# A change to a kernel

A Trainium2 kernel in raw Bass. Each change is traced through the code before it is run; then its result is given, and at the end why.

## The inputs

From the reference program:

~~~python
D_MODEL = 1024
BATCH = 1
SEQ = 256
DEPTH = 2
DEC_BATCH = 8
DEC_SEQ = 4
PAST_LEN = 2048
PAGE_SIZE = 128
N_MIXERS = 2
N_CONV_LAYERS = (DEPTH + N_MIXERS - 1) // N_MIXERS
N_RET_LAYERS = DEPTH // N_MIXERS
CONV_DIM = D_MODEL
CONV_WIDTH = 3
RET_HEADS = 4
RET_DK = D_MODEL // RET_HEADS
RET_DV = 2 * RET_DK
RET_CHUNK = 128
ROPE_BASE = 10000.0
N_MEM = 256
XA_HEADS = 4
XA_DIM = D_MODEL // XA_HEADS
XA_WIDTH = XA_HEADS * XA_DIM
N_GROUPS = 4
EXPERTS_PER_GROUP = 8
N_EXPERTS = N_GROUPS * EXPERTS_PER_GROUP
TOP_K_IN_GROUP = 2
EXPERT_FF = 256
EPS = 1e-6
CONV_MIX_W = 3 * CONV_DIM
CONV_IN = CONV_MIX_W + XA_WIDTH
CONV_OUT_IN = CONV_DIM + XA_WIDTH
RET_MIX_W = 2 * RET_HEADS * RET_DK + 2 * RET_HEADS * RET_DV
RET_IN = RET_MIX_W + XA_WIDTH
RET_OUT_IN = RET_HEADS * RET_DV + XA_WIDTH
kernel_name = 'hybrid_conv_retention_hmoe_step'
_drawn_inputs = setup_inputs
def setup_inputs(seed: int = 0) -> dict:
    key = jax.random.key(seed)
    ks = jax.random.split(key, 24)
    f32 = jnp.float32
    def nrm(k, shape, scale):
        return jax.random.normal(k, shape, f32) * scale
    return {
        'x_prompt': nrm(ks[0], (BATCH, SEQ, D_MODEL), 1.0),
        'x_sample': nrm(ks[1], (DEC_BATCH, DEC_SEQ, D_MODEL), 1.0),
        'state_conv': nrm(ks[2], (N_CONV_LAYERS, DEC_BATCH, CONV_WIDTH - 1, CONV_DIM), 1.0),
        'state_ret': nrm(ks[3], (N_RET_LAYERS, DEC_BATCH, RET_HEADS, RET_DK, RET_DV), 0.25),
        'cache_mem_k': nrm(ks[4], (DEPTH, DEC_BATCH, N_MEM, XA_HEADS, XA_DIM), 1.0),
        'cache_mem_v': nrm(ks[5], (DEPTH, DEC_BATCH, N_MEM, XA_HEADS, XA_DIM), 1.0),
        'mem_prompt': nrm(ks[6], (BATCH, N_MEM, D_MODEL), 1.0),
        'norm_mix': 1.0 + nrm(ks[7], (DEPTH, D_MODEL), 0.02),
        'norm_ffn': 1.0 + nrm(ks[8], (DEPTH, D_MODEL), 0.02),
        'mem_norm': 1.0 + nrm(ks[9], (DEPTH, D_MODEL), 0.02),
        'w_mem_kv': nrm(ks[10], (DEPTH, D_MODEL, 2 * XA_WIDTH), D_MODEL ** -0.5),
        'conv_w_in': nrm(ks[11], (N_CONV_LAYERS, D_MODEL, CONV_IN), D_MODEL ** -0.5),
        'conv_w': nrm(ks[12], (N_CONV_LAYERS, CONV_WIDTH, CONV_DIM), CONV_WIDTH ** -0.5),
        'conv_w_out': nrm(ks[13], (N_CONV_LAYERS, CONV_OUT_IN, D_MODEL), CONV_OUT_IN ** -0.5),
        'ret_w_in': nrm(ks[14], (N_RET_LAYERS, D_MODEL, RET_IN), D_MODEL ** -0.5),
        'ret_gn': 1.0 + nrm(ks[15], (N_RET_LAYERS, RET_HEADS * RET_DV), 0.02),
        'ret_w_out': nrm(ks[16], (N_RET_LAYERS, RET_OUT_IN, D_MODEL), RET_OUT_IN ** -0.5),
        'moe_w_group': nrm(ks[17], (DEPTH, D_MODEL, N_GROUPS), D_MODEL ** -0.5),
        'moe_w_router': nrm(ks[18], (DEPTH, D_MODEL, N_EXPERTS), D_MODEL ** -0.5),
        'moe_w_gate_up': nrm(ks[19], (DEPTH, N_EXPERTS, D_MODEL, 2 * EXPERT_FF), D_MODEL ** -0.5),
        'moe_w_down': nrm(ks[20], (DEPTH, N_EXPERTS, EXPERT_FF, D_MODEL), EXPERT_FF ** -0.5),
        'final_norm': 1.0 + nrm(ks[21], (D_MODEL,), 0.02),
    }
def setup_inputs(seed=0):
    import zlib
    import numpy as np
    out = dict(_drawn_inputs(seed))
    spreads = {}
    factors = {'mem_norm': 2.768, 'ret_gn': 3.099, 'final_norm': 2.752}
    for name, (base, spread) in spreads.items():
        noise = np.random.default_rng([zlib.crc32(name.encode()), seed]).standard_normal(out[name].shape)
        drawn = base * np.exp(spread * noise) if base else spread * noise
        out[name] = __import__('jax').numpy.asarray(drawn.astype(out[name].dtype))
    for name, factor in factors.items():
        out[name] = (out[name] * factor).astype(out[name].dtype)
    return out
~~~

## The kernel

This version passes the check below. Parts that the changes do not touch are left out, as marked.

~~~python
from contextlib import ExitStack
import numpy as np
import concourse.bass as bass
from concourse import mybir
F32 = mybir.dt.float32
I32 = mybir.dt.int32
U32 = mybir.dt.uint32
ALU = mybir.AluOpType
ACT = mybir.ActivationFunctionType
AX = mybir.AxisListType
P = 128
D = 1024
KD = D // P
TP, NB, NS = 256, 8, 4
TD = NB * NS
T = TP + TD
PAST = 2048
NM = 256
H = 4
DV = 512
FF = 256
NE, NG = 32, 4
EPG = NE // NG
EPS = 1e-6
SLOT = 4096
R = 7
SPILL = 6
FILL = 1
CAP = 32
PASSES = -(-T // CAP)
PK = 4
PACKS = NE // PK
SPILL_PE = {"picked": 1, "turned": 2, "gate_up": 3, "gates_turned": 4, "act_turned": 5, "rows": 6}
SPILL_DVE = {"began": 1, "selected": 2, "gated": 3, "x_out": 7, "xt_out": 9, "gates_out": 10, "silu": 11, "act": 12,
             "actT_out": 13, "rows_out": 15, "added": 23}
STEP_PE, STEP_DVE = 14, 22
FIRST = ((0, 2), (2, 4), (4, 8))
PIECE = (0, 0, 1, 1, 2, 2, 2, 2)
BIG = 3.0e38
BLK = [(0, 128), (128, 128), (256, 32)]
# ... lines 41 to 47 stand in the diff
        out += [("gu", (l, i, c)) for c in range(4)]
        if l == 0 and i in MEMORY_IN:
            out.append(("kv1", MEMORY_IN[i]))
        out += [("dn", (l, i, n)) for n in range(2)]
    return out
HOLD = 3
RIN_BLOCKS = (2, 3, 5, 6, 8, 9, 11, 12)
SEQ_B = ([("rin", 0)]
         + [x for h in range(H) for x in [("rin", 3 * h + c) for c in (1, 2, 3)] + [("st", 2 * h + f) for f in range(2)]]
         + [("rin", 13)]
         + [("kc1", c) for c in range(4)] + [("vc1", c) for c in range(4)] + [("rout", c) for c in range(6)])
SEQ = SEQ_A + pack_sequence(0) + SEQ_B + pack_sequence(1)
EXTRA = {("gu", (0, 1, 1)): 0, ("gu", (0, 1, 2)): 4, ("gu", (1, 1, 1)): 1, ("gu", (1, 1, 2)): 2, ("gu", (1, 1, 3)): 3,
         ("gu", (0, 0, 3)): 5, ("gu", (1, 0, 3)): 6,
         ("dn", (1, 2, 1)): 8, ("gu", (1, 3, 0)): 9, ("dn", (0, 2, 1)): 10,
         ("dn", (0, 2, 0)): 11}
PARTS_AHEAD_OF = {("dn", (0, 0, 0)): ((("gu", (0, 1, 2)), 0), (("gu", (0, 0, 3)), 0)),
                  ("gu", (0, 1, 0)): ((("gu", (0, 1, 1)), 0), (("gu", (0, 1, 1)), 1)),
                  ("gu", (0, 1, 3)): ((("gu", (0, 0, 3)), 1), (("gu", (0, 1, 2)), 1)),
                  ("kv1", 0): ((("gu", (0, 0, 3)), 2), (("gu", (0, 1, 1)), 2)),
                  ("gu", (0, 3, 0)): ((("dn", (0, 2, 1)), 0), (("dn", (0, 2, 1)), 1),
                                      (("dn", (0, 2, 0)), 0), (("dn", (0, 2, 0)), 1)),
                  ("gu", (1, 0, 0)): ((("gu", (1, 1, 1)), 0), (("gu", (1, 1, 1)), 1), (("gu", (1, 0, 3)), 0),
                                      (("gu", (1, 1, 3)), 0), (("gu", (1, 1, 3)), 1)),
                  ("dn", (1, 1, 0)): ((("gu", (1, 1, 2)), 0), (("gu", (1, 0, 3)), 1)),
                  ("dn", (1, 1, 1)): ((("gu", (1, 0, 3)), 2), (("gu", (1, 0, 3)), 3), (("gu", (1, 0, 3)), 4)),
                  ("gu", (1, 3, 1)): ((("dn", (1, 2, 1)), 0), (("gu", (1, 3, 0)), 0))}
BY_HALVES = {("gu", (0, 1, 3)): 0, ("dn", (1, 1, 0)): 1}
HELD_BEFORE = {("dn", (1, 2, 1)): ("gu", (1, 1, 1)), ("gu", (1, 3, 0)): ("gu", (1, 1, 2)),
               ("dn", (0, 2, 1)): ("gu", (0, 1, 1)), ("dn", (0, 2, 0)): ("gu", (0, 1, 2))}
SPLIT = ("gu", (1, 2, 0))
RING = [name for name in SEQ if name not in EXTRA]
for held in range(HOLD + 1):
    RING.insert(RING.index(("rin", 0)) + 1 + R * held, ("held", held))
AT = {name: n for n, name in enumerate(RING)}
LOADS = {name: sum(1 for m in range(n % R, n + 1, R) if RING[m][0] != "held") for n, name in enumerate(RING)}
SPILL_AT = {("dn", (l, PACKS - 1, 1)): l for l in range(2)}
def constant_columns():
    cols = [("ident", P), ("ones", P), ("tri", P), ("cos", T), ("sin", T),
            ("decay", H * 2 * P), ("dmask", TD), ("inner", H * NS), ("tail", 2 * H), ("kvm", 2 * H), ("fold", P),
            ("neghalf", 3), ("thr", PASSES - 1), ("slots", CAP)]
    at, out = 0, {}
    for n, w in cols:
        out[n] = (at, w)
        at += w
    return out, at
def parameter_columns():
    cols = [("mix0", 8), ("mix1", 8), ("ffn0", 8), ("ffn1", 8), ("mem0", 8), ("mem1", 8), ("final", 8),
            ("gn", 16), ("cw", 24), ("eps", 1)]
    at, out = 0, {}
    for n, w in cols:
        out[n] = (at, w)
        at += w
    return out, at
CC, NCC = constant_columns()
PC, NPC = parameter_columns()
def build(nc, a):
    with ExitStack() as ctx:
# ... lines 106 to 108 left out
        def S(name):
            if name not in sems:
                sems[name] = ctx.enter_context(nc.semaphore(name))
            return sems[name]
# ... lines 113 to 126 left out
        def ar(off, n):
            return arena[:, off:off + n]
        def v3(ap, k):
            return ap.rearrange("p (k t) -> p k t", k=k)
        def v4(ap, o, k):
            return ap.rearrange("p (o k n) -> p o k n", o=o, k=k)
        HM1, KTO, VO, SQO, CATO, PHO, QMO = 0, 2048, 4096, 6144, 8448, 15360, 18688
# ... lines 134 to 142 left out
        qx = v3(ar(PHO, 8 * T), 8)
# ... lines 144 to 151 left out
        kept = v3(ar(PHO + 2752, T), 2)
        u_sb = v3(ar(PHO + 2752 + T, T), 2)
# ... lines 154 to 156 left out
        second_w = [v3(ring[:, held + 8 * T + 1024:held + 8 * T + 1536], 4), v3(ar(SQO + 1760, 512), 4)]
        zr = v3(ar(PHO, 4 * T), 4)
        kept_r, u_r, rot2 = v3(ar(PHO + 4 * T, T), 2), v3(ar(PHO + 5 * T, T), 2), ar(PHO + 6 * T, T)
        full = [ar(SQO + 576 + 306 * i, 306) for i in range(2)]
        yc = [ar(SQO + 1188 + 288 * i, T) for i in range(2)]
        stc = v3(ar(PHO + 2304, 128), 8)
        cvp = v3(ar(PHO + 2432, 16), 8)
        cvs = v3(ar(PHO + 2448, 128), 8)
        Pm = [hT_[:, 256 * i:256 * i + 256] for i in range(2)]
        PT = [v3(hT_[:, 512 + 512 * i:1024 + 512 * i], 2) for i in range(2)]
        od = hT_[:, 1536:1792]
        mx, nb_, rs, rr = (small[:, 9 * i:9 * i + 9] for i in range(4))
        qTh, kTh = v3(ar(PHO, 576), 2), v3(ar(PHO + 576, 576), 2)
        vtok = v3(ar(PHO + 2304, 1024), 2)
        s1, on = v3(ar(HM1, 1024), 2), v3(ar(HM1 + 1024, 1024), 2)
        ktail, ST = v3(ar(SQO, 512), 2), ar(SQO + 512, 384)
        rot = ar(SQO + 896, 288)
        dec = CATO + 16 * T
        early = v3(ar(CATO + 2048, KD * T), KD)
        cosr, sinr = ar(SQO + 1184, T), ar(SQO + 1472, T)
        vdec, odec, ocr = ar(dec, 512), ar(dec + 512, 512), ar(dec + 1024, 512)
        kvar = [ar(dec + 1536 + 256 * i, 256) for i in range(2)]
        STd = ar(dec + 2048, TD)
        th = [ar(SQO + 1184 + 288 * i, T) for i in range(2)]
        bn6, mv, gv = small[:, 36:48], small[:, 48:52], small[:, 52:56]
        idle = small[0:1, 62:63]
        nrm = ar(PHO + 2752, 576)
        ms, rstd = nrm[:, 0:288], nrm[:, 288:576]
        ro = [PHO]
        def rt(n, dt=F32):
            x = ar(ro[0], n)
            ro[0] += n
# ... lines 189 to 202 stand in the diff
        cmx, cgt, npf = rt(1), rt(PASSES - 1), rt(1)
        rk = v3(rt(3 * NE), 3)
        router = rt(576)
        wr_sb, lpart = router[:, 0:288], router[:, 288:576]
        ms3, rstd3 = rt(3), rt(3)
        npass = small[:, 60:62].bitcast(I32)
        ROUTE = 1728
        assert ro[0] <= PHO + ROUTE and PHO + ROUTE + 3072 <= 20992
        XGO = CATO + 2048 + SLOT
        htok_ = v3(ar(PHO + ROUTE, 2048), 2)
        htok = [htok_[:, b, :] for b in range(2)]
        htok3 = ar(PHO + ROUTE + 2048, 256)
        yo_, xg_ = [ar(CATO + o, 1024) for o in (2048, 4096)], [ar(CATO + o, 1024) for o in (3072, 5120)]
        onehot = ar(SQO, 3 * P).rearrange("p (b c s) -> p b c s", b=3, c=PK)
        gated = ar(SQO + 384, 3 * P).rearrange("p (b c s) -> p b c s", b=3, c=PK)
        onehot_m, gated_m = v3(ar(SQO, 3 * P), 3), v3(ar(SQO + 384, 3 * P), 3)
        act_, tg = ar(SQO + 768, FF), ar(SQO + 1024, FF)
        actT = v3(ar(SQO + 1280, FF), 2)
        GT = ar(SQO + (KD - 1) * T, T)
        xgT = v3(ar(XGO, 1024), KD)
        xgT_x, xg_x = v3(ar(HM1, 1024), KD), ar(HM1 + 1024, 1024)
        def slot(s):
            return ring[:, s * SLOT:(s + 1) * SLOT]
        def landed(eng, name):
            n = AT[name]
            eng.wait_ge(S(f"landed{n % R}"), 16 * LOADS[name])
            return slot(n % R)
        def beside(name):
            half, waves = SLOT // 2, CC["cos"][0]
            return {0: (ar(CATO, half), ar(CATO + 4608, 1536), ar(CATO + 4096, 512)),
                    1: (ar(KTO, half), ar(VO, half)),
# ... lines 234 to 236 left out
                    5: (ar(PHO + ROUTE + 2304, 1536), ar(KTO + 1024, 1024), ar(SQO + 768, 1536)),
# ... lines 238 to 243 left out
        def first_half():
            waves = CC["cos"][0]
            return ar(PHO + ROUTE + 2304, 1536), cst[:, waves + 1088:waves + 1600]
# ... lines 247 to 272 left out
        def wait_used(eng, name):
            k, c = name
            if k in ("gu", "dn"):
                l, i, part = c
                eng.wait_ge(S("gu_sum" if k == "gu" else "y_sum"), (4 if k == "gu" else 2) * (PACKS * l + i) + part + 1)
                return
            sem, v = {"kv0": ("kv_sum", 2 * (c + 1)), "kv1": ("kv_sum", 8 + 2 * (c + 1)),
# ... lines 280 to 299 left out
            return c % 2 == 0 and c + 2 < OUT_CHUNKS[i]
        def out_order(i):
            order = [("t3", 0), ("t1", 0), ("t2", 0), ("t4", 0)]
            for c in range(OUT_CHUNKS[i] - 1):
                for what in OUT_STEPS:
                    order.append((what, c))
                    if what in BESIDE and turns_next(i, c):
                        order.append((BESIDE[what], c // 2 + 1))
            return order + [("tile", o) for o in range(4, KD)]
        OUT_ORDER = [{key: n + 1 for n, key in enumerate(out_order(i))} for i in range(2)]
        RIN_FIRST = CIN_MIXED + len(OUT_ORDER[0])
        OUT_FIRST = (CIN_MIXED, RIN_FIRST + 4 + 5 * len(RIN_BLOCKS))
        def out_mixed(i, what, c):
            return OUT_FIRST[i] + OUT_ORDER[i][(what, c)]
        def tile_done(i, o):
            if o >= 4:
                return out_mixed(i, "tile", o)
            return out_mixed(i, "x21" if o < 2 else "x12", OUT_CHUNKS[i] - 2)
        def projected(i, c, p):
            return (0, 7 * 3 + 4, 7 * 3 + 4 + 7 * 5 + 4)[i] + 7 * c + p
        OUT_PRODUCT = {"p7": 1, "p1": 2, "p2": 3, "p6": 4, "p5": 5, "p4": 6, "p3": 7}
        def out_summed(i, what, c):
            return (0, 3 * 3 + 5 * len(RIN_BLOCKS))[i] + 3 * c + {"s3": 1, "s1": 2, "s4": 3}[what]
        def out_kept(i, c):
            return (CIN_KEPT, CIN_KEPT + 3 + 3 * len(RIN_BLOCKS))[i] + c + 1
        def out_quarter(i, c, q):
            return v4(slot(AT[(("cout", "rout")[i], c)] % R)[:, q * quarter:(q + 1) * quarter], 2, 4)
        def out_turned(i, b):
            at = ((CATO + 16 * T, KTO), (SQO, PHO + ROUTE, CATO))[i][b]
            return [v3(ar(at + 2 * T * n, 2 * T), 4) for n in range(4)]
        def out_banks():
            return [v3(bank[b][:, 0:T], 2) for b in (3, 2, 1, 4)]
# ... lines 332 to 338 stand in the diff
            return RIN_FIRST + 4 + 5 * RIN_BLOCKS.index(c) + ("c11", "u3", "c22", "c21", "c12").index(what) + 1
        def rin_kept(what, c):
            return CIN_KEPT + 3 + 3 * RIN_BLOCKS.index(c) + ("p1", "u2", "p5").index(what) + 1
        def rin_summed(what, c):
            return 3 * 3 + 5 * RIN_BLOCKS.index(c) + {"s3": 1, "s2": 3, "s1": 4, "s4": 5}[what]
        def rin_quarter(c, q):
            w = slot(AT[("rin", c)] % R)[:, q * quarter:(q + 1) * quarter]
            return [v3(w[:, 512 * o:512 * o + 512], 4) for o in range(2)]
        def rin_whole(c, q):
            return slot(AT[("rin", c)] % R)[:, q * quarter:(q + 1) * quarter]
        def quad_banks(h):
            return bank[4:8] if h == H - 1 else bank[0:4]
        def block_banks(c):
            return [v3(bank[b][:, 0:T], 2) for b in ((0, 1, 7, 4) if c % 3 == 2 else (0, 1, 2, 3))]
        def cin_quarter(c, q):
            return v4(slot(AT[("cin", c)] % R)[:, q * quarter:(q + 1) * quarter], 2, 4)
        def cin_banks(c):
            return [v3(bank[4 * (c % 2) + n][:, 0:T], 2) for n in range(4)]
        @block.sync
        def _(sp):
            sp.dma_start(par[:, :], a["par"]).then_inc(S("par_in"), 16)
            half = SLOT // 2
            for q, (k0, k1) in enumerate(FIRST):
                sp.dma_start(memT[:, k0:k1, :], a["memT"][:, k0:k1, :]).then_inc(S(f"mem_in{q}"), 16)
                sp.dma_start(slot(0)[:, 256 * k0:256 * k1], a["wkv"][0][:, 256 * k0:256 * k1]) \
                  .then_inc(S(f"first_keys{q}"), 16)
            sp.dma_start(cst[:, 0:2 * P], a["cst"][:, 0:2 * P]).then_inc(S("ones_in"), 16)
            def source(name):
                k, c = name
                if k in ("kv0", "kv1"):
                    return a["wkv"][4 * int(k[2]) + c]
                if k in ("kc0", "kc1", "vc0", "vc1"):
                    return a[k[0] + "c"][4 * int(k[2]) + c]
                if k in ("gu", "dn"):
                    l, i, part = c
                    return a[k][((4 if k == "gu" else 2) * (PACKS * l + i)) + part]
                return a[k][c]
            def spill(L):
                sp.wait_ge(S(f"npass{L}"), 1)
                more = sp.value_load(npass[0:1, L:L + 1], min_val=0, max_val=PASSES - 1)
                with sp.If(more > 0):
                    sp.wait_ge(S("y_added"), KD * PACKS * (L + 1))
                    with sp.Fori(0, more) as p:
                        with sp.Fori(0, PACKS) as i:
                            sp.wait_ge(S(f"spill_dve{L}"), p * (STEP_DVE * PACKS) + i * STEP_DVE + SPILL_DVE["began"])
                            for j in range(SPILL):
                                src = a["gu"][bass.ds(i * 4 + (L * 4 * PACKS + j), 1)] if j < 4 else \
                                    a["dn"][bass.ds(i * 2 + (L * 2 * PACKS + j - 4), 1)]
# ... lines 387 to 435 left out
            for name in RING:
                for other, part in PARTS_AHEAD_OF.get(name, ()):
                    load_part(other, part)
                if name == ("gu", (1, 0, 0)):
# ... lines 440 to 470 left out
        def _(pe):
# ... lines 472 to 648 left out
            def partial_logits(i, k):
# ... lines 650 to 653 left out
                pe.matmul(bank[6][0:NG + NE, 0:T], wr[:, k, :], xT[:, k, :], start=(k == 0), stop=(k == KD - 2),
# ... lines 655 to 678 left out
            def partial_sums(i):
                E = NG + NE
# ... lines 681 to 687 left out
            def last_sums(i):
                E, k = NG + NE, KD - 1
# ... lines 690 to 698 left out
            def route(i):
                for _ in range(FILL):
# ... lines 701 to 719 left out
            def picked_decode():
                for m in range(4):
                    r = slice(32 * m, 32 * m + 32)
                    pe.matmul(bank[X_BANKS[m]][:, 0:256], onehot_m[r, 2, :], htok3[r, :], start=True, stop=False,
                              skip_group_check=True)
            def picked_prompt(m):
                for b in range(2):
                    mm = pe.matmul(bank[X_BANKS[m]][:, 0:256], onehot_m[:, b, :], htok[b][:, m * 256:(m + 1) * 256],
                                   start=False, stop=(b == 1), skip_group_check=True)
                return mm
            def gate_up_landed(L, i, c):
                name = ("gu", (L, i, c))
# ... lines 732 to 740 left out
            def down_landed(L, i, n):
                name = ("dn", (L, i, n))
# ... lines 743 to 762 left out
                        mm = pe.matmul(out if n == 0 else v3(out, 2), actT[:, f, 32 * e:32 * e + 32],
                                       wv[2 * e + f] if n == 0 else wv[:, 2 * e + f], start=(f == 0), stop=(f == 1),
                                       skip_group_check=True)
                return mm
            def down_quarter(s, w):
                wv = w.rearrange("p (s e f n) -> p s e f n", s=2, e=PK, f=2)
                for f in range(2):
                    for e in range(PK):
                        mm = pe.matmul(bank[6 - s][32 * e:32 * e + 32, 0:256], actT[:, f, 32 * e:32 * e + 32],
                                       wv[:, s, e, f, :], start=(f == 0), stop=(f == 1), skip_group_check=True)
                return mm
            def turn_gates():
                for b, (t0, n) in enumerate(BLK):
                    mm = pe.transpose(bank[7][:, t0:t0 + n], gated_m[0:n, b, :], C("ident", n)[:, 0:n])
                return mm
            def turn_act():
                for f in range(2):
                    mm = pe.transpose(bank[3][:, f * P:(f + 1) * P], act_[:, f * P:(f + 1) * P], C("ident"))
                return mm
            def turn_picked(n, src):
                for k in range(4):
                    mm = pe.transpose(bank[n][:, k * P:(k + 1) * P], src[:, (4 * n + k) * P:(4 * n + k + 1) * P],
                                      C("ident"))
                return mm
            def spread(L, o, b):
                return pe.matmul(bank[b][:, 0:T], yo_[L][:, o * P:(o + 1) * P], GT, start=True, stop=True)
            def experts(L):
                def pick(i):
                    pe.wait_ge(S("selected"), PACKS * L + i + 1)
                    if i >= 2:
                        pe.wait_ge(S("y_out_a"), PACKS * L + i - 1)
                        pe.wait_ge(S("y_out_d"), PACKS * L + i - 1)
# ... lines 795 to 805 stand in the diff
                        if o == 0:
                            pe.wait_ge(S("y_out_a"), PACKS * L + i + 1)
                        if o == 0 and i:
                            pe.wait_ge(S("y_added"), KD * PACKS * L + KD * i)
                        if o == 4:
                            pe.wait_ge(S("y_out_d"), PACKS * L + i + 1)
                        if o == 6 and L == 1 and i == PACKS - 1:
                            pe.wait_ge(S("y_out_a"), 2 * PACKS + 1)
                        if o == 1 and i != PACKS - 2:
                            pe.wait_ge(S("actT_out"), PACKS * L + min(i + 2, PACKS))
                        if o >= 3:
                            pe.wait_ge(S("y_added"), KD * PACKS * L + KD * i + o - 2)
                        spread(L, o, SPREAD[i == PACKS - 2][o % 3]).then_inc(S("spread"), 1)
                def last_quarters():
                    i = PACKS - 1
                    pe.wait_ge(S("last_half"), 16)
                    down_quarter(0, slot(AT[RING[-1]] % R)).then_inc(S("y_sum"), 1)
                    down_quarter(1, landed(pe, RING[-1])).then_inc(S("y_sum"), 1)
                    combine(i, (4, 5))
                    pe.wait_ge(S("squares_added"), 6)
                    final_sums((0,), "squared", KD * NORM["final"])
# ... lines 827 to 834 stand in the diff
                        more = pe.value_load(npass[0:1, L:L + 1], min_val=0, max_val=PASSES - 1)
                    if i >= 2:
                        pe.wait_ge(S("y_added"), KD * PACKS * L + KD * (i - 1))
                    for c in range(4):
                        if c < 2:
                            pe.wait_ge(S("xt_out_a"), 4 * (PACKS * L + i) + 2 * c + 2)
                        if c == 2:
                            pe.wait_ge(S("xt_out_d"), PACKS * L + i + 1)
                        if c == 2 and i == PACKS - 1:
                            combine(i - 1, range(0, 5))
# ... lines 845 to 850 stand in the diff
                        pick(i + 1)
                    if i == 0:
                        pe.wait_ge(S(f"npass{L}"), 1)
                    if L == 0 and i in MEMORY_IN:
                        j = 2 * MEMORY_IN[i]
                        if j:
                            pe.wait_ge(S("kv1_out"), j)
                        memory_kv(1, j)
                        memory_kv(1, j + 1)
                    pe.wait_ge(S("gated"), PACKS * L + i + 1)
                    if i:
                        pe.wait_ge(S("gt_out"), PACKS * L + i)
                    turn_gates().then_inc(S("gt_turned"), 1)
                    if L == 0 and i in MEMORY_IN:
                        pe.wait_ge(S("kv1_out"), 2 * MEMORY_IN[i] + 2)
                    pe.wait_ge(S("act_ready"), PACKS * L + i + 1)
                    turn_act().then_inc(S("act_turned"), 1)
                    if i and i < PACKS - 1:
                        combine(i - 1)
                    if i + 1 < PACKS:
                        turn_x(i + 1)
                    pe.wait_ge(S("actT_out"), PACKS * L + i + 1)
                    for n in range(2):
                        if i == PACKS - 1 and L == 1 and n == 1:
                            last_quarters()
                            break
                        down_half(n, down_landed(L, i, n)).then_inc(S("y_sum"), 1)
                        if i == PACKS - 1:
                            combine(i, range(4 * n, 4 * n + 4))
                with pe.If(more > 0):
                    pe.wait_ge(S("y_added"), KD * PACKS * L + KD * PACKS)
                    with pe.Fori(0, more) as p:
                        with pe.Fori(0, PACKS) as i:
                            it = p * PACKS + i
                            pe.wait_ge(S(f"spill_dve{L}"), it * STEP_DVE + SPILL_DVE["selected"])
                            picked_decode()
                            for m in range(4):
                                mm = picked_prompt(m)
                            mm.then_inc(S(f"spill_pe{L}"), 1)
                            pe.wait_ge(S(f"spill_dve{L}"), it * STEP_DVE + SPILL_DVE["x_out"])
                            turn_picked(0, xg_x)
                            turn_picked(1, xg_x).then_inc(S(f"spill_pe{L}"), 1)
# ... lines 893 to 1181 left out
        def _(act):
# ... lines 1183 to 1202 left out
            def keep_out(i):
                top, side, third, fifth = out_banks()
                for c in range(OUT_CHUNKS[i] - 1):
# ... lines 1206 to 1208 left out
                    act.activation(out_u[i], top, ACT.Copy).then_inc(S("kept"), 1)
            def residual_squares(i):
                keep_out(i)
                for k in range(KD):
                    if k:
                        rows_out(i, k - 1)
                    if k == KD - 1:
                        act.wait_ge(S("partial"), (KD - 1) * (i + 1))
                        act.activation(lpart[0:NG + NE, :], bank[6][0:NG + NE, 0:T], ACT.Copy) \
# ... lines 1218 to 1284 left out
            def route(i):
# ... lines 1286 to 1294 left out
                for b in range(3):
                    act.activation(g4[:, b, :], lg4[:, b, :], ACT.Exp, bias=ng[:, b:b + 1],
                                   scale=rstd3[:, b:b + 1], accum_out=gs[:, b:b + 1]).then_inc(S("gate_exps"), 1)
                act.wait_ge(S("gate_maxima"), 2 * i + 2)
                for b in range(3):
                    act.activation(e8[:, b, :], em8[:, b, :], ACT.Exp, bias=ne[:, b:b + 1],
                                   scale=rstd3[:, b:b + 1], accum_out=es[:, b:b + 1]).then_inc(S("gate_exps"), 1)
            def experts(L):
                xg, yo = xg_[L], yo_[L]
                def picked_out(i):
                    for m in (0, 2):
                        act.wait_ge(S("x_picked"), 4 * PACKS * L + 4 * i + m + 1)
                        act.activation(xg[:, m * 256:(m + 1) * 256], bank[X_BANKS[m]][:, 0:256], ACT.Copy) \
                           .then_inc(S("xg_out_a"), 1)
                def turned_out(i):
                    act.wait_ge(S("xg_turned"), 2 * PACKS * L + 2 * i + 1)
                    for k in range(4):
                        act.activation(xgT[:, k, :], bank[0][:, k * P:(k + 1) * P], ACT.Copy,
                                       scale=G(f"ffn{L}")[:, k:k + 1]).then_inc(S("xt_out_a"), 1)
                picked_out(0)
                turned_out(0)
                for i in range(PACKS):
# ... lines 1317 to 1321 left out
                    if i + 1 < PACKS:
                        picked_out(i + 1)
                    if L == 0 and i in MEMORY_IN:
                        memory_ahead(2 * MEMORY_IN[i], 2 * MEMORY_IN[i] + 1)
# ... lines 1326 to 1329 left out
                    if i + 1 < PACKS:
                        turned_out(i + 1)
# ... lines 1332 to 1435 left out
        def _(dve):
# ... lines 1437 to 1535 left out
            def residual(i):
                V_(dve.memset(lg4, 0.0))
                top, side, third, fifth = out_banks()
                for c in range(OUT_CHUNKS[i] - 1):
# ... lines 1540 to 1557 left out
                    dve.tensor_tensor(out_u[i], out_u[i], third, ALU.add).then_inc(S("mixing"), 1)
                    dve.wait_ge(S("mixing"), out_mixed(i, "w", c))
                    dve.tensor_tensor(both, both, out_u[i].unsqueeze(2).to_broadcast([P, 2, 2, half_t]), ALU.add) \
# ... lines 1561 to 1581 left out
                       .then_inc(S("mixing"), 1)
                    for k in {4: (1,), 5: (2, 3), 6: (4, 5, 6), 7: ()}[o]:
                        add_square(f"ffn{i}", T, k)
            def route(i):
                dve.wait_ge(S("logits"), i + 1)
                V_(dve.tensor_reduce(gmax, rlg, AX.X, ALU.max))
                V_(dve.tensor_tensor(pen, rlg, gmax.unsqueeze(2).to_broadcast([P, 3, NG]), ALU.is_equal))
                V_(dve.scalar_tensor_tensor(out=pen, in0=C("slots")[:, 0:NG].unsqueeze(1).to_broadcast([P, 3, NG]),
                                            scalar=-float(NE + 1), in1=pen, op0=ALU.add, op1=ALU.mult))
                V_(dve.tensor_reduce(gf, pen, AX.X, ALU.min))
                V_(dve.tensor_tensor(pen, pen, gf.unsqueeze(2).to_broadcast([P, 3, NG]), ALU.not_equal))
                V_(dve.scalar_tensor_tensor(out=lem, in0=pen.unsqueeze(3).to_broadcast([P, 3, NG, EPG]), scalar=-BIG,
                                            in1=rle.rearrange("p b (g e) -> p b g e", g=NG),
                                            op0=ALU.mult, op1=ALU.add))
                lemf = lem.rearrange("p b g e -> p b (g e)")
                for b in range(3):
                    dve.max(em8[:, b, :], lemf[:, b, :]).then_inc(S("top"), 1)
                for b in range(3):
                    dve.wait_ge(S("top"), 3 * i + b + 1)
                    ins = dve.max_index(ei8[:, b, :], em8[:, b, :], lemf[:, b, :])
                V_(ins)
                V_(dve.tensor_scalar(ef, ei8[:, :, 0:2], 1.0, None, ALU.add))
                V_(dve.tensor_tensor(oh, C("slots").unsqueeze(1).unsqueeze(1).to_broadcast([P, 3, 2, NE]),
                                     ef.unsqueeze(3).to_broadcast([P, 3, 2, NE]), ALU.is_equal))
                dve.tensor_tensor(M, oh[:, :, 0, :], oh[:, :, 1, :], ALU.add).then_inc(S("chosen"), 1)
                dve.tensor_copy(lg4[:, 0:2, :], rlg[:, 0:2, :])
                dve.tensor_copy(lg4[0:TD, 2, :], rlg[0:TD, 2, :]).then_inc(S("chosen"), 1)
                dve.wait_ge(S("chosen"), 2 * i + 1)
                dve.wait_ge(S("ranks"), i + 1)
                ranks = v3(bank[5][:, 0:4 * NE], 4)
                dve.scalar_tensor_tensor(out=rk[:, 0:2, :], in0=ranks[:, 0:2, :], scalar=1.0, in1=M[:, 0:2, :],
                                         op0=ALU.add, op1=ALU.mult)
                V_(dve.tensor_copy(M[:, 2, :], ranks[:, 3, :]))
                V_(dve.scalar_tensor_tensor(out=rk[:, 2, :], in0=ranks[:, 2, :], scalar=1.0, in1=M[:, 2, :],
                                            op0=ALU.add, op1=ALU.mult))
            def gates_known(i):
                dve.wait_ge(S("rstd_tok"), i + 1)
                dve.scalar_tensor_tensor(out=ng, in0=gmax, scalar=-1.0, in1=rstd3, op0=ALU.mult, op1=ALU.mult) \
                   .then_inc(S("gate_maxima"), 1)
                dve.scalar_tensor_tensor(out=ne, in0=em8[:, :, 0], scalar=-1.0, in1=rstd3, op0=ALU.mult, op1=ALU.mult) \
                   .then_inc(S("gate_maxima"), 1)
                dve.wait_ge(S("gate_exps"), 6 * i + 6)
                V_(dve.reciprocal(es, es))
                V_(dve.tensor_tensor(pe2, e8[:, :, 0:2], es.unsqueeze(2).to_broadcast([P, 3, 2]), ALU.mult))
                V_(dve.tensor_tensor(fr, pe2[:, :, 0], pe2[:, :, 1], ALU.add))
                V_(dve.tensor_tensor(fr, fr, gs, ALU.mult))
                V_(dve.reciprocal(fr, fr))
                V_(dve.tensor_scalar(fr, fr, 0.5, None, ALU.mult))
                V_(dve.tensor_tensor(pe2, pe2, fr.unsqueeze(2).to_broadcast([P, 3, 2]), ALU.mult))
                for k in range(2):
                    V_(dve.tensor_tensor(prod[:, :, k, :], oh[:, :, k, :],
                                         pe2[:, :, k].unsqueeze(2).to_broadcast([P, 3, NE]), ALU.mult))
                V_(dve.tensor_tensor(Gm, prod[:, :, 0, :], prod[:, :, 1, :], ALU.add))
            def passes_known(i):
                dve.wait_ge(S("counted"), i + 1)
                V_(dve.tensor_reduce(cmx[0:1, :], bank[4][0:1, 0:NE], AX.X, ALU.max))
                V_(dve.tensor_scalar(cgt[0:1, :], C("thr")[0:1, :], cmx[0:1, 0:1], None, ALU.is_lt))
                V_(dve.tensor_reduce(npf[0:1, :], cgt[0:1, :], AX.X, ALU.add))
                dve.tensor_copy(npass[0:1, i:i + 1], npf[0:1, :]).then_inc(S(f"npass{i}"), 1)
            def chosen_slots(e):
                return dve.tensor_tensor(onehot, C("slots").unsqueeze(1).unsqueeze(1).to_broadcast([P, 3, PK, CAP]),
                                         rk[:, :, bass.ds(e, PK)].unsqueeze(3).to_broadcast([P, 3, PK, CAP]),
                                         ALU.is_equal)
            def slot_gates(e):
                return dve.tensor_tensor(gated, onehot,
                                         Gm[:, :, bass.ds(e, PK)].unsqueeze(3).to_broadcast([P, 3, PK, CAP]), ALU.mult)
            def silu_up(done):
                done(dve.scalar_tensor_tensor(out=tg, in0=tg, scalar=1.0, in1=bank[2][:, 0:FF],
                                              op0=ALU.add, op1=ALU.mult))
                return dve.tensor_tensor(act_, tg, bank[2][:, FF:2 * FF], ALU.mult)
            def add_rows(o, b):
                return dve.tensor_tensor(xT[:, o, :], xT[:, o, :], bank[b][:, 0:T], ALU.add)
            def gained_rows(L, n, dst):
                g = G(f"ffn{L}")[:, 4 * n:4 * n + 4].unsqueeze(2).to_broadcast([P, 4, P])
                return dve.tensor_tensor(dst[:, 4 * n:4 * n + 4, :], v3(bank[n][:, :], 4), g, ALU.mult)
            def experts(L):
                xg, yo = xg_[L], yo_[L]
                def select(i):
                    chosen_slots(PK * i).then_inc(S("selected"), 1)
                def gates(i):
                    dve.wait_ge(S("selected"), PACKS * L + i + 1)
                    slot_gates(PK * i).then_inc(S("gated"), 1)
                def picked_out(i):
                    for m in (1, 3):
                        dve.wait_ge(S("x_picked"), 4 * PACKS * L + 4 * i + m + 1)
                        dve.tensor_copy(xg[:, m * 256:(m + 1) * 256], bank[X_BANKS[m]][:, 0:256]).then_inc(S("xg_out_d"), 1)
                def turned_out(i):
                    dve.wait_ge(S("xg_turned"), 2 * PACKS * L + 2 * i + 2)
                    gained_rows(L, 1, xgT).then_inc(S("xt_out_d"), 1)
                def add_pack(i, part=range(KD)):
                    for o in part:
# ... lines 1673 to 1682 stand in the diff
                for i in range(PACKS):
                    if i == PACKS - 1:
                        dve.wait_ge(S(f"npass{L}"), 1)
                        more = dve.value_load(npass[0:1, L:L + 1], min_val=0, max_val=PASSES - 1)
                    if i == PACKS - 1:
                        add_pack(i - 1)
                    dve.wait_ge(S("tanh"), PACKS * L + i + 1)
                    silu_up(lambda ins: V_(ins)).then_inc(S("act_ready"), 1)
                    if i + 1 < PACKS:
                        picked_out(i + 1)
                    dve.wait_ge(S("act_turned"), PACKS * L + i + 1)
                    dve.tensor_copy(actT, v3(bank[3][:, 0:FF], 2)).then_inc(S("actT_out"), 1)
                    if i and i < PACKS - 1:
                        add_pack(i - 1)
                    if i + 1 < PACKS:
                        turned_out(i + 1)
                        dve.wait_ge(S("gt_turned"), PACKS * L + i + 1)
                        gates(i + 1)
                    if i + 2 < PACKS:
                        dve.wait_ge(S("gated"), PACKS * L + i + 2)
                        select(i + 2)
                    if i == PACKS - 1:
                        add_pack(i, range(4))
                    if i == PACKS - 1 and L == 1:
                        for k in range(1, 4):
                            dve.wait_ge(S("squared"), KD * NORM["final"] + k + 1)
                            ins = dve.tensor_tensor(hT[:, 0, :], hT[:, 0, :], hT[:, k, :], ALU.add)
                            if k < 3:
                                V_(ins)
                        ins.then_inc(S("squares_added"), 1)
                    dve.wait_ge(S("y_sum"), 2 * PACKS * L + 2 * i + 2)
                    if i == PACKS - 1 and L == 1:
# ... lines 1715 to 1718 left out
                with dve.If(more > 0):
                    dve.wait_ge(S("y_added"), KD * PACKS * L + KD * PACKS)
                    dve.memset(cmx[0:1, :], 0.0).then_inc(S(f"spill_dve{L}"), 1)
                    with dve.Fori(0, more) as p:
                        dve.tensor_scalar(rk, rk, -float(CAP), None, ALU.add).then_inc(S(f"spill_shift{L}"), 1)
                        with dve.Fori(0, PACKS) as i:
# ... lines 1725 to 1727 left out
                            dve.wait_ge(S(f"spill_dve{L}"), it * STEP_DVE + SPILL_DVE["selected"])
# ... lines 1729 to 2017 left out
        def _(pool):
# ... lines 2019 to 2036 left out
            def route(i):
# ... lines 2038 to 2041 left out
                for c in range(OUT_CHUNKS[i] - 1):
                    other_sums(i, c)
                    if c == 0:
                        pool.wait_ge(S("router_in"), 16 * (i + 1))
                        pool.tensor_tensor(v3(wr_sb, KD), v3(wr_sb, KD),
                                           G(f"ffn{i}").unsqueeze(2).to_broadcast([P, KD, NG + NE]), ALU.mult) \
# ... lines 2048 to 2163 left out
def lay_out(x):
# ... lines 2165 to 2199 left out
    o["wr"] = np.ascontiguousarray(w.reshape(2, KD, P, NG + NE).transpose(0, 2, 1, 3).reshape(2, P, KD * 36))
    o["gu"] = np.ascontiguousarray(x["moe_w_gate_up"].reshape(2, PACKS, PK, 4, 2, P, 2 * FF)
# ... lines 2202 to 2205 left out
    o["dn"] = w.reshape(4 * PACKS, P, SLOT)
# ... lines 2207 to 2230 left out
~~~

## The check

Each version is built for the chip and then run in the instruction-level simulator with its race detector on. The run must end, and the outputs must be finite and agree with the reference within bounds. A version can fail by a data race, a semaphore race, a deadlock, NaN or inf, wrong values, a read of memory that it has not written, or a refusal by the build. The simulator fills memory that was never written with NaN and refuses most reads of bytes that still belong to an earlier tile. The race detector takes semaphore waits and drains, with what follows from them, as order. Queue order serves between TensorE's matmuls and transposes, except in the row-tile case below; on another engine it does not order a compute instruction's write after an earlier compute instruction's read, whatever the distance. It also counts as data races, when nothing orders them, two engines on one PSUM bank and 32-partition quadrant, reads included; two matmuls from different row tiles of one tiling mode into one bank and quadrant; and two Pool instructions in which different Q7 cores both read or both write the same 16 partitions, the cores being counted from each operand's start partition. A wait on an engine's compute instruction covers its earlier compute instructions. Most reads of SBUF or PSUM bytes last written under another tensor's name are refused, padding included.

## Change 1, to the kernel above

~~~diff
--- before.py
+++ after.py
@@ -41,7 +41,7 @@
 LOGG = [float(np.log1p(-np.exp2(-5.0 - h))) for h in range(H)]
 SEQ_A = ([("kv0", c) for c in range(4)] + [("cin", c) for c in range(8)] + [("kc0", c) for c in range(4)]
          + [("vc0", c) for c in range(4)] + [("cout", c) for c in range(4)])
-MEMORY_IN = {1: 0, 2: 1, 4: 2, 5: 3}
+MEMORY_IN = {2: 0, 4: 1, 5: 2, 6: 3}
 def pack_sequence(l):
     out = []
     for i in range(PACKS):
@@ -189,14 +189,15 @@
             return x if dt == F32 else x.bitcast(dt)
         rlx = v3(bank[0][:, 0:120], 3)
         rlg, rle = rlx[:, :, 0:NG], rlx[:, :, NG:NG + NE]
+        lem = rt(96).rearrange("p (b g e) -> p b g e", b=3, g=NG)
+        pen, ef, gf = v3(rt(12), 3), v3(rt(6), 3), rt(3)
+        ro[0] = PHO + 256
         em8, e8 = (v3(rt(24), 3) for _ in range(2))
         ei8 = v3(rt(24, U32), 3)
         g4, lg4 = v3(rt(12), 3), v3(rt(12), 3)
-        gmax, gf, ng, ne, gs, es, fr = (rt(3) for _ in range(7))
-        pen = v3(rt(12), 3)
-        lem = rt(96).rearrange("p (b g e) -> p b g e", b=3, g=NG)
-        ef, pe2, idxf = (v3(rt(6), 3) for _ in range(3))
-        assert ro[0] == PHO + 243
+        gmax, ng, ne, gs, es, fr = (rt(3) for _ in range(6))
+        pe2 = v3(rt(6), 3)
+        assert ro[0] == PHO + 376
         oh = rt(192).rearrange("p (b k e) -> p b k e", b=3, k=2)
         prod = rt(192).rearrange("p (b k e) -> p b k e", b=3, k=2)
         M, Gm = v3(rt(96), 3), v3(rt(96), 3)
@@ -332,7 +333,7 @@
         LAST_BANKS = (1, 4, 2, 3)
         TOKEN_TILE = 0
         token_bank = bank[LAST_BANKS[TOKEN_TILE]]
-        out_u = (v3(ar(PHO + 2752 + T, T), 2), v3(ar(PHO + 243, T), 2))
+        out_u = (v3(ar(PHO + 2752 + T, T), 2), v3(ar(PHO + 376, T), 2))
         def rin_count(c, p):
             return sum(7 if d in RIN_BLOCKS else 4 for d in range(c)) + p
         def rin_mixed(what, c):
@@ -795,11 +796,20 @@
                     picked_decode()
                     for m in range(4):
                         picked_prompt(m).then_inc(S("x_picked"), 1)
+                def turn_half(i, n):
+                    pe.wait_ge(S("xg_out_a"), 2 * PACKS * L + 2 * i + n + 1)
+                    pe.wait_ge(S("xg_out_d"), 2 * PACKS * L + 2 * i + n + 1)
+                    turn_picked(n, xg_[L]).then_inc(S("xg_turned"), 1)
                 def turn_x(i):
                     for n in range(2):
-                        pe.wait_ge(S("xg_out_a"), 2 * PACKS * L + 2 * i + n + 1)
-                        pe.wait_ge(S("xg_out_d"), 2 * PACKS * L + 2 * i + n + 1)
-                        turn_picked(n, xg_[L]).then_inc(S("xg_turned"), 1)
+                        turn_half(i, n)
+                def first_rows():
+                    pe.wait_ge(S("selected"), PACKS * L + 1)
+                    picked_decode()
+                    for m in range(3):
+                        picked_prompt(m).then_inc(S("x_picked"), 1)
+                    turn_half(0, 0)
+                    picked_prompt(3).then_inc(S("x_picked"), 1)
                 def combine(i, part=range(KD)):
                     pe.wait_ge(S("gt_out"), PACKS * L + i + 1)
                     for o in part:
@@ -827,8 +837,7 @@
                     combine(i, (6, 7))
                     final_sums(range(4, KD), "squared", KD * NORM["final"]).then_inc(S("final_sum"), 1)
                 pe.wait_ge(S("htok_scaled"), 3 * (L + 1))
-                pick(0)
-                turn_x(0)
+                first_rows()
                 for i in range(PACKS):
                     if i == PACKS - 1:
                         pe.wait_ge(S(f"npass{L}"), 1)
@@ -845,6 +854,8 @@
                         if c == 3 and i == PACKS - 1:
                             combine(i - 1, range(5, KD))
                         gate_up_chunk(c, gate_up_landed(L, i, c), xgT).then_inc(S("gu_sum"), 1)
+                        if i == 0 and c == 0:
+                            turn_half(0, 1)
                     if i == 0:
                         count_chosen()
                     if i + 1 < PACKS:
@@ -1673,10 +1684,10 @@
                         dve.wait_ge(S("spread"), KD * PACKS * L + KD * i + o + 1)
                         add_rows(o, SPREAD[i == PACKS - 2][o % 3]).then_inc(S("y_added"), 1)
                 select(0)
+                picked_out(0)
+                turned_out(0)
                 gates_known(L)
                 gates(0)
-                picked_out(0)
-                turned_out(0)
                 dve.wait_ge(S("gated"), PACKS * L + 1)
                 select(1)
                 passes_known(L)
~~~

### Trace

1. Hunks in order.
 - `MEMORY_IN` becomes `{2: 0, 4: 1, 5: 2, 6: 3}`: moves the four `kv1` loads in `pack_sequence(0)`, hence `RING`, `AT`, `LOADS`, and the packs in which PE and ACT handle `memory_kv`.
 - Router scratch at `PHO`: `lem`, `pen`, `ef`, `gf` now start at `PHO`; `ro[0]` is set to `PHO + 256`; `idxf` is gone; the assert says 376.
 - `out_u[1]` moves from `PHO+243` to `PHO+376`.
 - PE: `turn_half` and `first_rows` are added; they touch `x_picked`, `xg_out_a`, `xg_out_d`, `xg_turned`, `X_BANKS`, banks 0 and 1.
 - PE: `pick(0); turn_x(0)` becomes `first_rows()`.
 - PE: `turn_half(0, 1)` after chunk 0 of pack 0.
 - DVE: `picked_out(0)` and `turned_out(0)` move ahead of `gates_known(L)` and `gates(0)`.

2. Ring order, layer 0, new. `pack_sequence(0)` gives per pack four `gu`, then `kv1` if `i in MEMORY_IN`, then two `dn`. `EXTRA` removes `gu(0,0,3)`, `gu(0,1,1)`, `gu(0,1,2)`, `dn(0,2,0)`, `dn(0,2,1)`. Counting from `gu(0,0,0)` as 0:
 - 0, 1, 2: `gu(0,0,0..2)`
 - 3, 4: `dn(0,0,0)`, `dn(0,0,1)`
 - 5: `gu(0,1,0)`; 6: `gu(0,1,3)`
 - 7, 8: `dn(0,1,0)`, `dn(0,1,1)`
 - 9 to 12: `gu(0,2,0..3)`
 - 13: `kv1 0`.
 In the old order `kv1 0` stood at 7, directly after `gu(0,1,3)`. The `held` entries go in after `("rin", 0)`, which lies in `SEQ_B`, so in this stretch all `R = 7` slots rotate and none is skipped.

3. Does any table key on the position of `kv1 0`? `PARTS_AHEAD_OF` does: `("kv1", 0): ((("gu", (0, 0, 3)), 2), (("gu", (0, 1, 1)), 2))`. SP runs `for name in RING: for other, part in PARTS_AHEAD_OF.get(name, ()): load_part(other, part)`. So the third part of `gu(0,0,3)` and the third part of `gu(0,1,1)` are issued only when SP reaches `kv1 0`. The table was not edited, so these loads move from before index 7 to before index 13.

4. Is part 2 of `gu(0,0,3)` real weight data? `EXTRA` gives region 5, and `beside` has `5: (ar(PHO + ROUTE + 2304, 1536), ar(KTO + 1024, 1024), ar(SQO + 768, 1536))`. The widths sum to 1536+1024+1536 = 4096 = `SLOT`; three parts make the whole chunk, and part 2 is its last 1536 columns. The other parts are issued elsewhere: part 0 ahead of `dn(0,0,0)`, part 1 ahead of `gu(0,1,3)`. No other printed entry loads part 2.

5. When does PE need it? Pack 0, `c == 3`: `gate_up_chunk(c, gate_up_landed(L, i, c), xgT).then_inc(S("gu_sum"), 1)`. This precedes pack 0's `turn_act` and `down_half`. The body of `gate_up_landed` is left out; it either waits for that part or the product reads bytes not yet loaded. The helper's name and the part semaphores it must serve point to the wait.

6. Can SP reach index 13 before PE passes that chunk? Slot n%7 is reused by index n after index n-7 has been used; `wait_used` gives the value.
 - Index 7, `dn(0,1,0)`: needs `gu(0,0,0)` used, `gu_sum >= 1`. Available.
 - Index 8: `gu(0,0,1)`, `gu_sum >= 2`. Available.
 - Index 9, `gu(0,2,0)`: `gu(0,0,2)`, `gu_sum >= 3`. Available.
 - Index 10, `gu(0,2,1)`: `dn(0,0,0)` used, which is `y_sum >= 2*(PACKS*0+0)+0+1 = 1`.
 `y_sum` first rises at `down_half(n, down_landed(L, i, n)).then_inc(S("y_sum"), 1)` at the end of pack 0. PE gets there only after chunk 3 of pack 0, which waits for part 2 of `gu(0,0,3)`, which SP issues only after index 12. SP therefore holds at index 10 and PE at `c == 3`. The cycle is closed.

7. Could another queue break it? `load_part` is called from the SP loop, and SP takes its instructions in program order. The lines between the call and the slot load are left out, but a load at index 10 without the wait would overwrite `dn(0,0,0)` before its use. With the old table the parts came just before index 7, at most after index 6, whose slot waits concern names before `gu(0,0,0)`. The old order had no such cycle. The same fault hits `gu(0,1,1)` part 2, needed at pack 1 chunk 1.

8. Router scratch. First group: `lem` 96, `pen` 12, `ef` 6, `gf` 3 = 117 words, below 256. Second group from 256: 24+24+24+12+12 = 96, six threes = 18, `pe2` 6, total 120, ending at 376. The assert holds. Then 192+192+96+96 gives 952, plus 1+8+1, 96, 576, 6 gives 1640, under `ROUTE = 1728`. `out_u[1]` covers 376 to 664, clear of `lg4` at 328 to 340, which `residual` clears early. No fault appears here.

9. `first_rows` counts. `turn_half(0, 0)` at L = 0 waits for `xg_out_a >= 1` and `xg_out_d >= 1`; ACT's m = 0 copy needs `x_picked >= 1` and DVE's m = 1 copy needs 2, and three increments come first. DVE's m = 3 copy needs 4, which comes after the turn. Chunk 0 needs `xt_out_a >= 2`; ACT's `turned_out(0)` follows its m = 2 copy, with `x_picked >= 3` met. `turn_half(0, 1)` follows chunk 0, and DVE's `turned_out` waits for `xg_turned >= 2`. These close by themselves, if ACT is free.

10. Is ACT free? ACT's `route` holds `act.wait_ge(S("gate_maxima"), 2 * i + 2)`. Those increments come from DVE's `gates_known`, now after `turned_out(0)`, which needs `xg_turned >= 2`, hence `xg_out_a >= 1` from ACT's `experts`. If ACT calls `route(L)` before `experts(L)`, a second cycle closes: ACT waits for DVE, DVE for PE, PE for ACT. The ACT call order is left out, so this remains a possibility.

11. Weighing. The cycle of steps 3 to 6 rests on printed ring order, the unedited `PARTS_AHEAD_OF` and the slot rotation, and holds on every schedule. Step 10 would be met earlier if ACT's order is the plain one, and it is also a hang. No increment or buffer fault was found ahead of either. The forecast is that the run stops in the first expert layer, with SP, PE and the engines behind them waiting on each other.

Verdict before the run: it deadlocks (chance of passing: 6 in 100).

### Result

The version deadlocked.

~~~text
DeadlockException: Deadlock detected!
simulate(): machine quiescent with 17 timeline(s) still parked — deadlock:
  core 0 I-142: parked on SemWait { wait: SyncWait { sync_type: semaphore, id: 130, ant_name: Some("gu_sum"), wait_mode: sem_ge_imm, wait_value: Some(1), wait_reg: None }, receive_overhead_ns: 0 }
  core 0 I-1828: parked on SemWait { wait: SyncWait { sync_type: semaphore, id: 187, ant_name: Some("xg_out_a"), wait_mode: sem_ge_imm, wait_value: Some(1), wait_reg: None }, receive_overhead_ns: 12 }
  core 0 I-6182: parked on SemWait { wait: SyncWait { sync_type: semaphore, id: 236, ant_name: Some("gate_maxima"), wait_mode: sem_ge_imm, wait_value: Some(1), wait_reg: None }, receive_overhead_ns: 4 }
  core 0 I-7615: parked on SemWait { wait: SyncWait { sync_type: semaphore, id: 186, ant_name: Some("x_picked"), wait_mode: sem_ge_imm, wait_value: Some(4), wait_reg: None }, receive_overhead_ns: 7 }
[cut]
~~~

## Trying a fix

Step 10: the waits for `gate_maxima` 1, `xg_out_a` 1 and `x_picked` 4 are its ACT, PE and DVE. The maxima must precede `picked_out(0)`; the rest can stay late. `gu_sum` 1 is SP's, at index 7; steps 3 to 6 name the ring cycle behind it, mended too.

~~~diff
--- before.py
+++ after.py
@@ -65,5 +65,5 @@
                   ("gu", (0, 1, 0)): ((("gu", (0, 1, 1)), 0), (("gu", (0, 1, 1)), 1)),
                   ("gu", (0, 1, 3)): ((("gu", (0, 0, 3)), 1), (("gu", (0, 1, 2)), 1)),
-                  ("kv1", 0): ((("gu", (0, 0, 3)), 2), (("gu", (0, 1, 1)), 2)),
+                  ("dn", (0, 1, 0)): ((("gu", (0, 0, 3)), 2), (("gu", (0, 1, 1)), 2)),
                   ("gu", (0, 3, 0)): ((("dn", (0, 2, 1)), 0), (("dn", (0, 2, 1)), 1),
                                       (("dn", (0, 2, 0)), 0), (("dn", (0, 2, 0)), 1)),
@@ -1626,5 +1626,5 @@
                 V_(dve.scalar_tensor_tensor(out=rk[:, 2, :], in0=ranks[:, 2, :], scalar=1.0, in1=M[:, 2, :],
                                             op0=ALU.add, op1=ALU.mult))
-            def gates_known(i):
+            def maxima_known(i):
                 dve.wait_ge(S("rstd_tok"), i + 1)
                 dve.scalar_tensor_tensor(out=ng, in0=gmax, scalar=-1.0, in1=rstd3, op0=ALU.mult, op1=ALU.mult) \
@@ -1632,4 +1632,5 @@
                 dve.scalar_tensor_tensor(out=ne, in0=em8[:, :, 0], scalar=-1.0, in1=rstd3, op0=ALU.mult, op1=ALU.mult) \
                    .then_inc(S("gate_maxima"), 1)
+            def gates_known(i):
                 dve.wait_ge(S("gate_exps"), 6 * i + 6)
                 V_(dve.reciprocal(es, es))
@@ -1685,4 +1686,5 @@
                         add_rows(o, SPREAD[i == PACKS - 2][o % 3]).then_inc(S("y_added"), 1)
                 select(0)
+                maxima_known(L)
                 picked_out(0)
                 turned_out(0)
~~~

DVE gives both maxima before it waits for `x_picked`, so ACT can finish its exponentials and reach `picked_out(0)`. The two weight parts are again issued before ring index 7, which breaks the second cycle. Semaphore totals and buffers do not change. The main risk is in left-out lines: `load_part`, `memory_kv` in its later packs, or the moved router scratch may hide a race. On the printed code a pass is more likely than not. Chance of passing: 76 in 100.

The patched version passed the check.

The pass confirms that the printed reorder on DVE breaks the reported cycle. It does not show that the `PARTS_AHEAD_OF` hunk was needed, since no run tested that hunk alone and `gate_up_landed` is left out; the patched version was not run on a chip. Giving `gu_sum` 1 to SP and `gate_maxima` 1 to ACT leans on left-out lines too. The patch cures the fault without added waits, and gives up only having the two maxima after `turned_out(0)`.

## Why change 1 failed

A wait can pass only if its increment comes from an instruction that does not itself stand behind that wait. The starting kernel kept to this by running `gates_known` before `picked_out(0)`. The change put both maxima behind DVE's wait for `x_picked` >= 4; PE gives the fourth only after `turn_half(0, 0)`, which needs `xg_out_a` >= 1 from ACT, and ACT waits for the maxima first.

The ring entry has a rule of its own: SP must issue a weight part before any slot wait whose release needs that part used. The old place of `kv1 0`, directly after `gu(0,1,3)`, kept to it. That second cycle holds only if the left-out `gate_up_landed` waits for part 2, and the failing run stopped before it.

The Trainium skill's page "Debugging Trainium Hangs" names unsatisfiable semaphore waits as a usual cause of hangs, so a chip would hang on the first cycle too.

The trace in hindsight. The outcome was right, but the forecast rested mainly on a cause that the run did not reach. Step 10 has the reported cycle, yet step 11 ranked the ring cycle above it.

Step 6 is false for this run: "Available" at index 7 needs `gu_sum` >= 1, which never came. "SP therefore holds at index 10 and PE at `c == 3`" is false too: PE stopped at `xg_out_a` >= 1, before chunk 0. Step 8's "`lg4` at 328 to 340" is false: `g4` is there, `lg4` is 340 to 352, still clear of 376.

Step 7's "The same fault hits `gu(0,1,1)` part 2" is false: SP's slot waits up to index 12 need at most `y_sum` >= 2, from pack 0, and `gu_sum` >= 5, from pack 1's chunk 0, which PE finishes before it needs that part at chunk 1. Steps 5 and 7 rest on left-out lines. Step 11's claim that the ring cycle rests on printed code and "holds on every schedule" is therefore unsupported, since it needs the wait in the left-out `gate_up_landed`. Step 10 left ACT's order open, yet the starting kernel fixes it: `experts` before `route` would have hung there, since DVE's `gates_known` waits for `gate_exps` ahead of its `picked_out(0)`, and ACT's turned copies need DVE's picked ones. The patched version has neither cycle, so its pass does not tell whether the ring cycle was real.

To carry over. When a block of waits is moved ahead of another on one engine, list the increments in the block now delayed and check whether any engine needs them before it can satisfy the moved waits. When ring entries move, recheck every table keyed on their names.
